# A change to a kernel

A Trainium2 kernel in Tile for eight cores. Each change is traced through the code before it is run; then its result is given, and at the end why.

## The inputs

From the reference program:

~~~python
D_MODEL = 1024
BATCH = 1
SEQ = 512
DEPTH = 1
ATTN_HEAD_DIM = 64
ATTN_Q_HEADS = 16
ATTN_KV_HEADS = 2
ATTN_GROUP = ATTN_Q_HEADS // ATTN_KV_HEADS
ATTN_WIDTH = ATTN_Q_HEADS * ATTN_HEAD_DIM
ATTN_KV_WIDTH = ATTN_KV_HEADS * ATTN_HEAD_DIM
WINDOW = 128
ATTN_BLOCK = 128
HGRN_EXPAND = 128
HGRN_HEADS = D_MODEL // HGRN_EXPAND
HGRN_K = HGRN_EXPAND
HGRN_V = D_MODEL // HGRN_HEADS
HGRN_KEY_WIDTH = HGRN_HEADS * HGRN_K
HGRN_WIDTH = HGRN_HEADS * HGRN_V
CHUNK = 64
FFN_HIDDEN = -(-(8 * D_MODEL) // (3 * 256)) * 256
EPS = 1e-6
NEG_INF = -1e30
IN_SPLITS = (ATTN_WIDTH, ATTN_KV_WIDTH, ATTN_KV_WIDTH,
             HGRN_KEY_WIDTH, HGRN_KEY_WIDTH, HGRN_WIDTH, HGRN_WIDTH,
             D_MODEL, D_MODEL)
IN_WIDTH = sum(IN_SPLITS)
kernel_name = "hybrid_swa_sink_hgrn2_gated_block"
_drawn_inputs = setup_float32
def setup_float32(seed: int = 0) -> dict:
    key = jax.random.key(0)
    ks = jax.random.split(key, 20)
    D, F = D_MODEL, FFN_HIDDEN
    nrm = lambda k, shape, fan_in: jax.random.normal(k, shape, jnp.float32) * fan_in ** -0.5
    gain = lambda k, shape: 1.0 + 0.05 * jax.random.normal(k, shape, jnp.float32)
    return {
        "x": jax.random.normal(ks[0], (BATCH, SEQ, D), jnp.float32),
        "norm_mix_g": gain(ks[1], (DEPTH, D)),
        "w_in": nrm(ks[2], (DEPTH, D, IN_WIDTH), D),
        "b_in": 0.01 * jax.random.normal(ks[3], (DEPTH, IN_WIDTH), jnp.float32),
        "attn_sinks": 0.5 * jax.random.normal(ks[4], (DEPTH, ATTN_Q_HEADS), jnp.float32),
        "hgrn_lb_logits": gain(ks[5], (DEPTH + 1, HGRN_KEY_WIDTH)),
        "hgrn_norm_g": gain(ks[6], (DEPTH, HGRN_WIDTH)),
        "w_branch_attn": nrm(ks[7], (DEPTH, ATTN_WIDTH, D), ATTN_WIDTH),
        "w_branch_hgrn": nrm(ks[8], (DEPTH, HGRN_WIDTH, D), HGRN_WIDTH),
        "w_out": nrm(ks[9], (DEPTH, D, D), D),
        "norm_ffn_g": gain(ks[10], (DEPTH, D)),
        "w_ffn_gate": nrm(ks[11], (DEPTH, D, F), D),
        "w_ffn_up": nrm(ks[12], (DEPTH, D, F), D),
        "w_ffn_down": nrm(ks[13], (DEPTH, F, D), F),
        "norm_final_g": gain(ks[14], (D,)),
    }
def setup_float32(seed=0):
    import zlib
    import numpy as np
    out = dict(_drawn_inputs(seed))
    spreads = {}
    factors = {'b_in': 5.456, 'attn_sinks': 8.0, 'hgrn_lb_logits': 8.0, 'hgrn_norm_g': 3.5}
    for name, (base, spread) in spreads.items():
        noise = np.random.default_rng([zlib.crc32(name.encode()), seed]).standard_normal(out[name].shape)
        drawn = base * np.exp(spread * noise) if base else spread * noise
        out[name] = __import__('jax').numpy.asarray(drawn.astype(out[name].dtype))
    for name, factor in factors.items():
        out[name] = (out[name] * factor).astype(out[name].dtype)
    return out
def setup_inputs():
    return {k: jnp.asarray(v).astype(jnp.bfloat16) for k, v in setup_float32(0).items()}
~~~

## The kernel

This version passes the check below.

~~~python
from concourse import mybir
import concourse.bass as bass
BF = mybir.dt.bfloat16
F32 = mybir.dt.float32
U8 = mybir.dt.uint8
ACTF = mybir.ActivationFunctionType
OP = mybir.AluOpType
AX = mybir.AxisListType
EPS = 1e-6
LNEXP = "natural_log_exp_and_others"
NEG = -1e30
def input_shard_spec():
    ax = ("core_a", "core_b", "hbm")
    return {
        "w_ffn_gate": (None, None, ax),
        "w_ffn_up": (None, None, ax),
        "w_ffn_down": (None, ax, None),
        "hgrn_lb_logits": (None, ax),
        "hgrn_norm_g": (None, ax),
        "attn_sinks": (None, ax),
        "norm_ffn_g": (None, ax),
    }
def kernel(tc, ins, outs):
    nc = tc.nc
    V, S, P, T = nc.vector, nc.scalar, nc.gpsimd, nc.tensor
    G = [list(range(8))]
    ET = mybir.EngineType
    with (
        tc.sbuf_pool(name="sb", bufs=1) as sb,
        tc.sbuf_pool(name="wk", bufs=2) as wk,
        tc.psum_pool(name="psA", bufs=6) as psA,
        tc.psum_pool(name="psB", bufs=2) as psB,
        tc.manual_schedule(engines={ET.Activation, ET.PE, ET.DVE, ET.Pool}),
    ):
        def mm_tile(name, shape=(128, 512)):
            return psA.tile(list(shape), F32, name=name, tag="mm")
        def tp_tile(name):
            return psB.tile([128, 1024], BF, name=name, tag="tp")
        pidg = nc.gpsimd.partition_id()
        xt = [sb.tile([128, 1152], BF, name=f"x{t}", tag=f"x{t}") for t in range(4)]
        xv = ins["x"][0].rearrange("(t p) d -> t p d", p=128)
        for t in range(4):
            nc.sync.dma_start(out=xt[t][:, 0:1024], in_=xv[t])
        pid = nc.sync.partition_id()
        bin_ = ins["b_in"]
        kvo = pidg // 4 * 64
        ident = sb.tile([128, 128], BF, name="ident")
        P.memset(ident[:], 0.0)
        P.affine_select(out=ident[:], in_=ident[:], compare_op=OP.not_equal, fill=1.0, base=0,
                        pattern=[[-1, 128]], channel_multiplier=1)
        rows1 = sb.tile([8, 128], BF, name="rows1")
        rows = sb.tile([11, 128], BF, name="rows")
        rowF = sb.tile([1, 128], BF, name="rowF")
        S.preload_act_table_set(LNEXP)
        S.dma_start(out=rows1[:], in_=ins["norm_mix_g"][0].rearrange("(k p) -> k p", p=128))
        S.dma_start(out=rows[9:11, :], in_=ins["hgrn_lb_logits"][:, :])
        S.dma_start(out=rows[8:9, :], in_=ins["hgrn_norm_g"][:, :])
        b6 = bin_[0, 1280:7424].rearrange("(j c) -> j c", c=1024)
        P.dma_start(out=rows[0:6, :], in_=b6[:, bass.ds(pidg * 128, 128)])
        P.dma_start(out=rows[6:7, :], in_=bin_[:, bass.ds(pidg * 128, 128)])
        P.dma_start(out=rows[7:8, :].rearrange("p (a c) -> p a c", a=2),
                    in_=bin_[:, bass.ds(kvo + 1024, 64)].unsqueeze(1).to_broadcast([1, 2, 64]))
        bv = sb.tile([128, 192], BF, name="bv")
        P.dma_start(out=bv[:, 0:128], in_=bin_[:, bass.ds(pidg * 128 + 3328, 128)].to_broadcast([128, 128]))
        P.dma_start(out=bv[:, 128:192], in_=bin_[:, bass.ds(kvo + 1152, 64)].to_broadcast([128, 64]))
        sinks = sb.tile([128, 2], BF, name="sinks")
        wi = ins["w_in"][0].rearrange("(k p) e -> p k e", p=128)
        def wslice(name, off):
            t = sb.tile([128, 8, 128], BF, name=name, tag=name)
            nc.sync.dma_start(out=t[:], in_=wi[:, :, bass.ds(pid * 128 + off, 128)])
            return t
        def colslice(name, src):
            t = sb.tile([128, 8, 128], BF, name=name)
            nc.sync.dma_start(out=t[:], in_=ins[src][0].rearrange("(k p) e -> p k e", p=128)[:, :, bass.ds(pid * 128, 128)])
            return t
        w_hf = wslice("w_hf", 2304)
        w_hq = wslice("w_hq", 1280)
        w_v = wslice("w_v", 3328)
        w_aq = wslice("w_aq", 0)
        w_kv = sb.tile([128, 8, 2, 128], BF, name="w_kv", tag="w_kv")
        nc.sync.dma_start(out=w_kv[:], in_=wi[:, :, 1024:1280].rearrange("p k (a c) -> p k a c", a=2))
        nc.sync.dma_start(out=sinks[:], in_=ins["attn_sinks"][:, :].to_broadcast([128, 2]))
        nc.sync.dma_start(out=rowF[:], in_=ins["norm_ffn_g"][:, :])
        w_hg = wslice("w_hg", 4352)
        w_gb = wslice("w_gb", 6400)
        w_ga = wslice("w_ga", 5376)
        w_bh = colslice("w_bh", "w_branch_hgrn")
        w_ba = colslice("w_ba", "w_branch_attn")
        xc = sb.tile([128, 4, 128], BF, name="xc")
        nc.sync.dma_start(out=xc[:], in_=ins["x"][0].rearrange("(t p) d -> p t d", p=128)[:, :, bass.ds(pid * 128, 128)])
        w_o = colslice("w_o", "w_out")
        w_g = sb.tile([128, 8, 352], BF, name="w_g")
        w_u = sb.tile([128, 8, 352], BF, name="w_u")
        w_d = sb.tile([128, 3, 1024], BF, name="w_d")
        gfin = sb.tile([64, 256], BF, name="gfin")
        nc.sync.dma_start(out=w_g[:], in_=ins["w_ffn_gate"][0].rearrange("(k p) e -> p k e", p=128))
        nc.sync.dma_start(out=w_u[:], in_=ins["w_ffn_up"][0].rearrange("(k p) e -> p k e", p=128))
        nc.sync.dma_start(out=w_d[:, 0:2, :], in_=ins["w_ffn_down"][0][0:256, :].rearrange("(m p) d -> p m d", p=128))
        nc.sync.dma_start(out=w_d[0:96, 2, :], in_=ins["w_ffn_down"][0][256:352, :])
        nc.sync.dma_start(out=gfin[:], in_=ins["norm_final_g"][:].rearrange("(j f) -> j f", j=4)
                          .unsqueeze(0).to_broadcast([16, 4, 256]))
        warm = sb.tile([128, 512], BF, name="warm")
        V.memset(warm[:], 0.0)
        eps = sb.tile([128, 1], F32, name="eps")
        V.memset(eps[:], EPS)
        wps = mm_tile("wps")
        for i in range(5):
            T.matmul(wps[:], lhsT=warm[:, 0:128], rhs=warm[:], start=True, stop=True)
        kz = sb.tile([128, 2, 512], BF, name="kz", tag="kz")
        V.memset(kz[:], 0.0)
        va = sb.tile([128, 4, 2, 128], BF, name="va", tag="va")
        V.memset(va[:], 0.0)
        ones_m = sb.tile([128, 128], BF, name="ones_m")
        V.memset(ones_m[:], 1.0)
        oneD = sb.tile([128, 128], BF, name="oneD")
        V.memset(oneD[:], 1.0 / 128)
        kvg = pidg // 4 * 64
        rmask = sb.tile([128, 8, 64], F32, name="rmask")
        P.memset(rmask[:], 1.0)
        P.memset(rmask[:, :, 0:1], 0.0)
        v2 = sb.tile([128, 4, 2, 128], BF, name="v2")
        P.memset(v2[:], 0.0)
        aT = sb.tile([128, 4, 128], BF, name="aT")
        P.memset(aT[:], 0.0)
        bvh = sb.tile([128, 64], BF, name="bvh")
        cm = sb.tile([128, 128], BF, name="cm")
        P.memset(cm[:], 1.0)
        P.affine_select(out=cm[:], in_=cm[:], compare_op=OP.is_ge, fill=0.0, base=0,
                        pattern=[[1, 128]], channel_multiplier=-1)
        P.memset(cm[0:64, 64:128], 0.0)
        cmu = sb.tile([128, 4, 128], U8, name="cmu")
        P.tensor_copy(cmu[:], cm[:].unsqueeze(1).to_broadcast([128, 4, 128]))
        g1 = sb.tile([128, 8], F32, name="g1")
        uT = sb.tile([128, 8, 512], BF, name="uT")
        ssq = sb.tile([128, 4], F32, name="ssq")
        rst = sb.tile([128, 4], F32, name="rst")
        dg = sb.tile([128, 4, 128], BF, name="dg")
        rb = sb.tile([128, 512], F32, name="rb")
        rbb = sb.tile([128, 512], BF, name="rbb")
        vec1_ps = mm_tile("vec_ps")
        T.matmul(vec1_ps[:, 0:8], lhsT=rows1[:], rhs=ident[0:8, 0:8], start=True, stop=True)
        tpx = [(psB if q < 2 else psA).tile([128, 2, 512], BF, name="tpx", tag="tp" if q < 2 else "mm")
               for q in range(4)]
        def sq(eng, t):
            j = wk.tile([128, 1024], BF, name="j")
            if eng is S:
                S.activation(j[:], xt[t][:, 0:1024], ACTF.Square, accum_out=ssq[:, t:t + 1])
            else:
                V.scalar_tensor_tensor(j[:], xt[t][:, 0:1024], 1.0, xt[t][:, 0:1024], OP.mult, OP.mult,
                                       accum_out=ssq[:, t:t + 1])
        def xT(t):
            for k in KORD:
                T.transpose(tpx[k // 2][:, k % 2, 128 * t:128 * t + 128], xt[t][:, 128 * k:128 * k + 128], ident[:])
        def evac(k, eng):
            if eng is S:
                S.activation(uT[:, k, :], tpx[k // 2][:, k % 2, :], ACTF.Copy, scale=g1[:, k:k + 1])
            else:
                V.tensor_scalar(uT[:, k, :], tpx[k // 2][:, k % 2, :], g1[:, k:k + 1], None, OP.mult)
        KORD = (2, 3, 0, 1, 6, 7, 4, 5)
        KHF = (2, 3, 0, 1, 6, 4, 7, 5)
        sq(S, 0)
        V.tensor_copy(g1[:], vec1_ps[:, 0:8])
        sq(V, 1)
        sq(S, 2)
        sq(V, 3)
        for t in range(4):
            xT(t)
        vec_ps = mm_tile("vec_ps")
        T.matmul(vec_ps[:, 0:11], lhsT=rows[:], rhs=ident[0:11, 0:11], start=True, stop=True)
        evac(2, S)
        evac(3, S)
        evac(0, V)
        evac(1, V)
        S.activation(rst[:], ssq[:], ACTF.Ln, bias=eps[:], scale=1.0 / 1024)
        S.activation(rst[:], rst[:], ACTF.Exp, scale=-0.5)
        vec = sb.tile([128, 11], F32, name="vec")
        V.tensor_copy(vec[:], vec_ps[:, 0:11])
        dd = sb.tile([128, 2], F32, name="dd")
        V.tensor_tensor(dd[:, 0:1], vec[:, 9:10], vec[:, 10:11], OP.subtract)
        V.tensor_tensor(dd[:, 1:2], vec[:, 10:11], vec[:, 9:10], OP.subtract)
        for t in (0, 1):
            V.tensor_scalar(dg[:, t, :], ident[:], rst[:, t:t + 1], None, OP.mult)
        for t in (2, 3):
            S.activation(dg[:, t, :], ident[:], ACTF.Copy, scale=rst[:, t:t + 1])
        evac(4, V)
        evac(6, S)
        evac(5, V)
        S.activation(dd[:], dd[:], ACTF.Exp, scale=-1.0)
        evac(7, S)
        S.activation(dd[:], dd[:], ACTF.Ln, bias=1.0)
        p_hf = mm_tile("p_hf")
        rb_ps = mm_tile("rb_ps")
        for i, k in enumerate(KHF):
            T.matmul(p_hf[:], lhsT=w_hf[:, k, :], rhs=uT[:, k, :], start=(i == 0), stop=(i == 7))
            if i == 4:
                for t in range(4):
                    T.matmul(rb_ps[:, 128 * t:128 * t + 128], lhsT=ones_m[:], rhs=dg[:, t, :], start=True, stop=True)
        S.activation(rb[:], rb_ps[:], ACTF.Copy)
        lbs = sb.tile([128, 2], F32, name="lbs")
        S.activation(lbs[:], dd[:], ACTF.Exp, scale=-1.0)
        S.activation(rbb[:], rb_ps[:], ACTF.Copy)
        lb, omlb = lbs[:, 0:1], lbs[:, 1:2]
        b_hq = vec[:, 0:1]
        b_aq, b_k = vec[:, 6:7], vec[:, 7:8]
        nvec = sb.tile([128, 6], F32, name="nvec")
        V.tensor_scalar(nvec[:], vec[:, 0:6], -1.0, None, OP.mult)
        hb = sb.tile([128, 6], F32, name="hb")
        V.tensor_scalar(hb[:], vec[:, 0:6], 0.5, None, OP.mult)
        ng2 = sb.tile([128, 1], F32, name="ng2")
        V.tensor_scalar(ng2[:], vec[:, 8:9], 0.5, None, OP.mult)
        def sigmoid(out, e, src, neg_bias):
            S.activation(e, src, ACTF.Exp, bias=neg_bias, scale=-1.0)
            S.activation(e, e, ACTF.Ln, bias=1.0)
            S.activation(out, e, ACTF.Exp, scale=-1.0)
        uNt = [sb.tile([128, 1152], BF, name=f"un{q}", tag=f"x{q}") for q in range(4)]
        uN = [uNt[k // 2][:, 512 * (k % 2):512 * (k % 2) + 512] for k in range(8)]
        nomlb = sb.tile([128, 1], F32, name="nomlb")
        t_hf = sb.tile([128, 512], F32, name="t_hf", tag="b")
        V.tensor_tensor(t_hf[:], p_hf[:], rb[:], OP.mult)
        P.tensor_tensor(uN[6], uT[:, 6, :], rbb[:], OP.mult)
        P.tensor_tensor(uN[7], uT[:, 7, :], rbb[:], OP.mult)
        p_hq = mm_tile("p_hq")
        for k in range(8):
            T.matmul(p_hq[:], lhsT=w_hq[:, k, :], rhs=uT[:, k, :], start=(k == 0), stop=(k == 7))
        sig = sb.tile([128, 512], F32, name="sig", tag="sig")
        sigmoid(sig[:], t_hf[:], t_hf[:], nvec[:, 1:2])
        V.tensor_scalar(nomlb[:], omlb, -1.0, None, OP.mult)
        for k in range(4):
            V.tensor_tensor(uN[k], uT[:, k, :], rbb[:], OP.mult)
        logf = sb.tile([128, 512], F32, name="logf", tag="logf")
        S.activation(logf[:], sig[:], ACTF.Ln, bias=lb, scale=omlb)
        kk_ = sb.tile([128, 512], BF, name="kk", tag="kk")
        P.tensor_scalar(kk_[:], sig[:], nomlb[:], omlb, OP.mult, OP.add)
        t_hq = sb.tile([128, 512], F32, name="t_hq", tag="d")
        V.tensor_tensor(t_hq[:], p_hq[:], rb[:], OP.mult)
        sq_ = sb.tile([128, 512], F32, name="sq", tag="sq")
        sigmoid(sq_[:], sq_[:], t_hq[:], nvec[:, 0:1])
        V.tensor_tensor(uN[4], uT[:, 4, :], rbb[:], OP.mult)
        V.tensor_tensor(uN[5], uT[:, 5, :], rbb[:], OP.mult)
        def proj(name, w, ks=range(8), ps=None):
            if ps is None:
                ps = mm_tile(name)
            for k in ks:
                T.matmul(ps[:], lhsT=w(k), rhs=uN[k], start=(k == 0), stop=(k == 7))
            return ps
        p_vh = mm_tile("p_vh")
        for t in range(4):
            for k in range(8):
                T.matmul(p_vh[:, 128 * t:128 * t + 128], lhsT=uT[:, k, 128 * t:128 * t + 128], rhs=w_v[:, k, :],
                         start=(k == 0), stop=(k == 7))
        vh = sb.tile([128, 4, 128], BF, name="vh")
        def vh_cp(t):
            V.scalar_tensor_tensor(vh[:, t, :], p_vh[:, 128 * t:128 * t + 128], rst[:, t:t + 1], bv[:, 0:128],
                                   OP.mult, OP.add)
        b = sb.tile([128, 512], F32, name="b", tag="b")
        V.tensor_tensor_scan(b[:], rmask[:].rearrange("p a c -> p (a c)"), logf[:], 0.0, OP.mult, OP.add)
        b3 = b[:].rearrange("p (c s) -> p c s", s=64)
        d = sb.tile([128, 8, 64], F32, name="dd_", tag="kz2")
        V.tensor_tensor(d[:], b3, b3[:, :, 31:32].to_broadcast([128, 8, 64]), OP.subtract)
        df = d[:].rearrange("p c s -> p (c s)")
        al = sb.tile([128, 7], F32, name="al")
        V.tensor_tensor(al[:].unsqueeze(2), d[:, 0:7, 63:64], b3[:, 1:8, 31:32], OP.add)
        E1 = sb.tile([128, 512], BF, name="E1", tag="E1")
        E2 = sb.tile([128, 512], BF, name="E2", tag="E2")
        S.activation(E2[:], df, ACTF.Exp, scale=-1.0)
        S.activation(E1[:], df, ACTF.Exp)
        S.activation(al[:], al[:], ACTF.Exp)
        vh_cp(0)
        vh_cp(1)
        kt = sb.tile([128, 512], BF, name="kt")
        qt = sb.tile([128, 512], BF, name="qt")
        V.tensor_tensor(kt[:], kk_[:], E2[:], OP.mult)
        vh_cp(2)
        vh_cp(3)
        w_k = sb.tile([128, 8, 2, 64], BF, name="w_k", tag="w_k")
        w_va = sb.tile([128, 8, 64], BF, name="w_va")
        P.tensor_copy(w_k[:, :, 0, :], w_kv[:, :, 0, bass.ds(kvg, 64)])
        P.tensor_copy(w_k[:, :, 1, :], w_kv[:, :, 0, bass.ds(kvg, 64)])
        P.tensor_copy(v2[0:64, :, 0, :], vh[0:64])
        P.tensor_copy(v2[64:128, :, 1, :], vh[64:128])
        P.tensor_copy(w_va[:], w_kv[:, :, 1, bass.ds(kvg, 64)])
        qs = sb.tile([128, 512], BF, name="qs", tag="qs")
        p_aq = proj("p_aq", lambda k: w_aq[:, k, :])
        wk_ = lambda k: w_k[:, k, :, :].rearrange("p a c -> p (a c)")
        p_k = proj("p_k", wk_, range(3))
        V.scalar_tensor_tensor(qs[:], t_hq[:], b_hq, sq_[:], OP.add, OP.mult)
        kTt = sb.tile([128, 4, 128], BF, name="kTt")
        tp = tp_tile("tpk")
        for p in range(4):
            T.transpose(tp[:, 128 * p:128 * p + 128], kt[:, 128 * p:128 * p + 128], ident[:])
        proj("p_k", wk_, range(3, 6), p_k)
        V.tensor_copy(kTt[:].rearrange("p a c -> p (a c)"), tp[:, 0:512])
        V.tensor_tensor(qt[:], qs[:], E1[:], OP.mult)
        qa = sb.tile([128, 512], BF, name="qa")
        S.activation(qa[:], p_aq[:], ACTF.Identity, bias=b_aq)
        amask = sb.tile([128, 2, 256], BF, name="amask")
        P.memset(amask[:], 0.0)
        P.affine_select(out=amask[:], in_=amask[:], compare_op=OP.is_ge, fill=NEG, base=-1,
                        pattern=[[0, 2], [1, 256]], channel_multiplier=-1)
        P.affine_select(out=amask[:], in_=amask[:], compare_op=OP.is_ge, fill=NEG, base=128,
                        pattern=[[0, 2], [-1, 256]], channel_multiplier=1)
        amask0 = sb.tile([128, 2, 160], BF, name="amask0")
        P.memset(amask0[:], NEG)
        P.tensor_copy(amask0[:, :, 32:160], amask[:, :, 128:256])
        for am in (amask, amask0):
            P.tensor_scalar(am[:, :, 0], sinks[:], 8.0, None, OP.mult)
        oneH = sb.tile([128, 2, 128], BF, name="oneH")
        P.memset(oneH[:], 0.0)
        for hd in range(2):
            P.memset(oneH[:, hd, 64 * hd:64 * hd + 64], 1.0)
        pp = {n: sb.tile([128, 2, 256], BF, name=f"pp{n}") for n in range(4)}
        P.memset(pp[0][:, :, 0:96], 0.0)
        vp = sb.tile([128, 3, 2, 128], BF, name="vp")
        P.tensor_scalar(bvh[:], bv[:, 128:192], 0.5, None, OP.mult)
        selj = sb.tile([128, 4, 16, 4], BF, name="selj")
        sele = sb.tile([128, 2, 16, 4], BF, name="sele")
        bsum = sb.tile([64, 16, 4], F32, name="bsum")
        idf = sb.tile([128, 16], F32, name="idf")
        i4 = sb.tile([64, 16], F32, name="i4")
        sg = sb.tile([128, 512], BF, name="sg")
        gF = sb.tile([128, 1], F32, name="gF")
        ya_t = sb.tile([128, 512], BF, name="ya_t")
        yh = sb.tile([128, 512], BF, name="yh")
        t1 = sb.tile([128, 512], F32, name="t1", tag="sq")
        sga = sb.tile([128, 512], BF, name="sga")
        sgb = sb.tile([128, 512], BF, name="sgb")
        St = sb.tile([128, 7, 128], BF, name="St")
        Tc = sb.tile([128, 7, 128], F32, name="Tc")
        py, po, U, sc, pT, pvs = {}, {}, {}, {}, {}, {}
        def a_score(n):
            k0 = 32 if n == 0 else 1
            nk = 160 if n == 0 else 256
            pss = mm_tile("pss")
            s_ = pss[:, 0:2 * nk].rearrange("p (h k) -> p h k", h=2)
            am = amask0 if n == 0 else amask
            T.matmul(s_[:, :, 0:k0], lhsT=ident[:], rhs=am[:, :, 0:k0], start=True, stop=True)
            T.matmul(s_[:, :, k0:nk], lhsT=ident[:], rhs=am[:, :, k0:nk], start=True, stop=False)
            T.matmul(s_[:, :, k0:nk], lhsT=qa[:, 128 * n:128 * n + 128],
                     rhs=kz[:, :, 128 * (n + 1) - nk + k0:128 * (n + 1)], start=False, stop=True)
            sc[n] = s_
        def a_exp(n):
            nk = 160 if n == 0 else 256
            mx = wk.tile([128, 2], F32, name="mx", bufs=4)
            V.tensor_reduce(mx[:], sc[n], AX.X, OP.max)
            nm = wk.tile([128, 2], F32, name="nm", bufs=4)
            V.tensor_scalar(nm[:], mx[:], -0.125, None, OP.mult)
            for hd in range(2):
                S.activation(pp[n][:, hd, 256 - nk:256], sc[n][:, hd, :], ACTF.Exp, bias=nm[:, hd:hd + 1], scale=0.125)
        def a_tr(n, eng=None):
            tpp = tp_tile("tpp")
            for hd in range(2):
                for kb in range(2):
                    T.transpose(tpp[:, 256 * hd + 128 * kb:256 * hd + 128 * kb + 128],
                                pp[n][:, hd, 128 * kb:128 * kb + 128], ident[:])
            pT[n] = wk.tile([128, 2, 2, 128], BF, name="pT", bufs=4)
            pf = pT[n][:].rearrange("p a b c -> p (a b c)")
            if eng is None:
                V.tensor_copy(pf, tpp[:, 0:512])
            else:
                S.activation(pf, tpp[:, 0:512], ACTF.Copy)
        def a_pv(n):
            h, i0 = n // 2, 128 * (n % 2)
            if n % 2 == 0:
                py[h] = mm_tile("py")
            terms = [(va[:, n, hd, :], hd, 1) for hd in range(2)]
            if n > 0:
                terms += [(vp[:, n - 1, hd, :], hd, 0) for hd in range(2)]
            for i, (v_, hd, kb) in enumerate(terms):
                T.matmul(py[h][:, i0:i0 + 128], lhsT=v_, rhs=pT[n][:, hd, kb, :],
                         start=(i == 0), stop=(i == len(terms) - 1))
            for i in range(4):
                T.matmul(py[h][:, 256 + i0:256 + i0 + 128], lhsT=oneH[:, i // 2, :], rhs=pT[n][:, i // 2, i % 2, :],
                         start=(i == 0), stop=(i == 3))
        def a_norm(h):
            rl = wk.tile([128, 256], F32, name="rl")
            S.activation(rl[:], py[h][:, 256:512], ACTF.Ln)
            S.activation(rl[:], rl[:], ACTF.Exp, scale=-1.0)
            V.tensor_tensor(ya_t[:, 256 * h:256 * h + 256], py[h][:, 0:256], rl[:], OP.mult)
        def va_mm():
            pva = pvs[0] = mm_tile("p_va")
            for t in range(4):
                for k in range(8):
                    T.matmul(pva[:, 64 * t:64 * t + 64], lhsT=uN[k][:, 128 * t:128 * t + 128], rhs=w_va[:, k, :],
                             start=(k == 0), stop=(k == 7))
        def va_cp():
            V.scalar_tensor_tensor(va[:, :, 0, 0:64], pvs[0][:, 0:256].rearrange("p (t c) -> p t c", t=4), 0.5,
                                   bvh[:].unsqueeze(1).to_broadcast([128, 4, 64]), OP.mult, OP.add)
            P.tensor_copy(va[:, :, 1, 64:128], va[:, :, 0, 0:64])
            P.tensor_copy(vp[:], va[:, 0:3])
            P.memset(vp[0:1], 0.0)
        def u_mm(i):
            U[i] = mm_tile("U")
            for p in (2 * i, 2 * i + 1):
                T.matmul(U[i][:, 256 * (p % 2):256 * (p % 2) + 256], lhsT=kTt[:, p, :],
                         rhs=v2[:, p, :, :].rearrange("p a c -> p (a c)"), start=True, stop=True)
        def state(c):
            uc = U[c // 4][:, 128 * (c % 4):128 * (c % 4) + 128]
            if c == 0:
                V.tensor_copy(Tc[:, 0, :], uc)
            else:
                V.scalar_tensor_tensor(Tc[:, c, :], Tc[:, c - 1, :], al[:, c - 1:c], uc, OP.mult, OP.add)
        def state_s(c):
            S.activation(St[:, c, :], Tc[:, c, :], ACTF.Copy, scale=al[:, c:c + 1])
        osq, lr = {}, {}
        def h_out(h):
            po[h] = mm_tile("po")
            for p in (2 * h, 2 * h + 1):
                o0 = 128 * (p % 2)
                T.matmul(po[h][:, o0:o0 + 128], lhsT=vh[:, p, :], rhs=aT[:, p, :], start=True, stop=False)
                for e in range(2):
                    c = 2 * p + e
                    if c == 0:
                        continue
                    T.matmul(po[h][:, o0 + 64 * e:o0 + 64 * e + 64], lhsT=St[:, c - 1, :],
                             rhs=qt[:, 64 * c:64 * c + 64], start=False, stop=(e == 1))
            osq[h] = wk.tile([128, 256], BF, name="osq")
            S.activation(osq[h][:], po[h][:, 0:256], ACTF.Square)
        def h_norm(h):
            sl = slice(256 * h, 256 * h + 256)
            pm = mm_tile("pm")
            T.matmul(pm[:, 0:256], lhsT=oneD[:], rhs=osq[h][:], start=True, stop=True)
            lr = wk.tile([128, 256], F32, name="lr")
            S.activation(lr[:], pm[:, 0:256], ACTF.Ln, bias=eps[:])
            S.activation(lr[:], lr[:], ACTF.Exp, scale=-0.5)
            V.scalar_tensor_tensor(t1[:, sl], po[h][:, 0:256], ng2[:], lr[:], OP.mult, OP.mult)
            V.tensor_tensor(yh[:, sl], t1[:, sl], sg[:, sl], OP.mult)
        Ya = [sb.tile([128, 8, 256], BF, name=f"Ya{h}") for h in range(2)]
        Yh = [sb.tile([128, 8, 256], BF, name=f"Yh{h}") for h in range(2)]
        Mg = [sb.tile([128, 8, n], BF, name=f"Mg{h}") for h, n in enumerate((128, 128, 128, 128))]
        Hg = [sb.tile([128, 8, n], BF, name=f"Hg{h}") for h, n in enumerate((128, 128, 128, 128))]
        Sg = sb.tile([128, 512], BF, name="Sg")
        Rc = [sb.tile([128, 1152], BF, name=f"Rc{t}") for t in range(3)]
        Rc3 = [sb.tile([128, n], BF, name=f"Rc3{i}") for i, n in enumerate((640, 512))]
        Fo = [sb.tile([64, 8, 256], BF, name=f"Fo{t}") for t in range(4)]
        P.memset(Sg[:], 0.0)
        shared = [y[:] for y in (*Ya, *Yh, *Mg, *Hg, Sg, *Rc, *Rc3, *Fo)]
        with tc.collective(replica_groups=G, shared_outs=shared, sems=22) as cc:
            si = iter(cc.sems)
            def bcast(dst, src, sync=None, **kw):
                s = next(si)
                inc = cc.remote_dma_broadcast_einops(dst, src, remote_sem=s, **kw)
                cc.wait_inc(s, inc, acquire=[dst if sync is None else sync])
            AGP = "R p f -> S p R f"
            w_gb_ = lambda k: w_gb[:, k, :]
            w_ga_ = lambda k: w_ga[:, k, :]
            w_hg_ = lambda k: w_hg[:, k, :]
            ps_a = mm_tile("ps_a")
            for p in range(4):
                T.matmul(ps_a[:, 128 * p:128 * p + 128], lhsT=kt[:, 128 * p:128 * p + 128],
                         rhs=qt[:, 128 * p:128 * p + 128], start=True, stop=True)
            proj("p_k", wk_, range(6, 8), p_k)
            V.copy_predicated(aT[:].rearrange("p a c -> p (a c)"), cmu[:].rearrange("p a c -> p (a c)"), ps_a[:])
            u_mm(0)
            u_mm(1)
            S.activation(kz[0:64, 0, :], p_k[0:64, :], ACTF.Identity, bias=b_k[0:64, :])
            S.activation(kz[64:128, 1, :], p_k[64:128, :], ACTF.Identity, bias=b_k[64:128, :])
            for c in range(4):
                state(c)
                state_s(c)
            va_mm()
            va_cp()
            a_score(0)
            a_exp(0)
            p_hg = proj("p_hg", w_hg_, range(4))
            a_score(1)
            for c in range(4, 7):
                state(c)
                state_s(c)
            a_exp(1)
            proj("p_hg", w_hg_, range(4, 8), p_hg)
            h_out(0)
            a_score(2)
            a_exp(2)
            sgf = sb.tile([128, 512], F32, name="sgf", tag="b")
            sigmoid(sg[:], sgf[:], p_hg[:], nvec[:, 3:4])
            a_score(3)
            a_tr(0)
            h_out(1)
            a_tr(1)
            h_norm(0)
            bcast(Yh[0][:], yh[:, 0:256], repeat=AGP)
            a_exp(3)
            p_gb = proj("p_g", w_gb_, range(0, 2))
            a_pv(0)
            a_pv(1)
            a_tr(2, S)
            h_norm(1)
            bcast(Yh[1][:], yh[:, 256:512], repeat=AGP)
            proj("p_g", w_gb_, range(2, 4), p_gb)
            a_norm(0)
            bcast(Ya[0][:], ya_t[:, 0:256], repeat=AGP)
            a_tr(3)
            a_pv(2)
            proj("p_g", w_gb_, range(4, 6), p_gb)
            a_pv(3)
            a_norm(1)
            bcast(Ya[1][:], ya_t[:, 256:512], repeat=AGP)
            proj("p_g", w_gb_, range(6, 8), p_gb)
            gF_ps = tp_tile("gF_ps")[:, 0:2]
            T.transpose(gF_ps[:, 0:1], rowF[:], ident[0:1, 0:1])
            V.tensor_copy(gF[:], gF_ps[:, 0:1])
            V.tensor_reduce(idf[:], ident[:].rearrange("p (r a) -> p a r", a=16), AX.X, OP.add)
            V.tensor_reduce(i4[:], ident[0:64, 0:64].rearrange("p (a j) -> p a j", j=4), AX.X, OP.add)
            V.memset(selj[:], 0.0)
            for j in range(4):
                V.tensor_copy(selj[:, j, :, j:j + 1], idf[:].unsqueeze(2))
            V.tensor_copy(bsum[:], i4[:].unsqueeze(2).to_broadcast([64, 16, 4]))
            for o in range(2):
                V.tensor_copy(sele[:, o, :, :], ident[:].rearrange("p (j o a) -> p a j o", o=2, a=16)[:, :, :, o])
            S.preload_act_table_set("exp_and_others")
            S.activation(sgb[:], p_gb[:], ACTF.Tanh, bias=hb[:, 5:6], scale=0.5)
            p_ga = proj("p_g", w_ga_)
            S.activation(sga[:], p_ga[:], ACTF.Tanh, bias=hb[:, 4:5], scale=0.5)
            S.preload_act_table_set(LNEXP)
            mT = sb.tile([128, 512], BF, name="mT", tag="qs")
            PCS = ((0, 128), (128, 128), (256, 128), (384, 128))
            def keep_warm(n):
                ps = psB.tile([128, 512], F32, name="wps", tag="tp")
                for _ in range(n):
                    T.matmul(ps[:], lhsT=warm[:, 0:128], rhs=warm[:], start=True, stop=True)
            def branch(w, src, o, n):
                pb = mm_tile("pb")
                for r in range(8):
                    T.matmul(pb[:, 0:n], lhsT=w[:, r, :], rhs=src[:, r, o:o + n], start=(r == 0), stop=(r == 7))
                return pb
            def merge(i):
                lo, n = PCS[i]
                sl = slice(lo, lo + n)
                pa = branch(w_ba, Ya[lo // 256], lo % 256, n)
                t_a = wk.tile([128, 256], F32, name="t_a")
                V.scalar_tensor_tensor(t_a[:, 0:n], sga[:, sl], 1.0, pa[:, 0:n], OP.add, OP.mult)
                pb = branch(w_bh, Yh[lo // 256], lo % 256, n)
                t_b = wk.tile([128, 256], F32, name="t_b")
                V.scalar_tensor_tensor(t_b[:, 0:n], sgb[:, sl], 1.0, pb[:, 0:n], OP.add, OP.mult)
                V.tensor_tensor(mT[:, sl], t_a[:, 0:n], t_b[:, 0:n], OP.add)
                bcast(Mg[i][:], mT[:, sl], repeat=AGP)
            hT = sb.tile([128, 512], BF, name="hT", tag="E1")
            hgT = sb.tile([128, 512], BF, name="hgT", tag="E2")
            rh = sb.tile([128, 512], F32, name="rh", tag="sig")
            hsq = sb.tile([128, 512], BF, name="hsq", tag="kk")
            def h_mm(i):
                lo, n = PCS[i]
                sl = slice(lo, lo + n)
                ph = mm_tile("ph")
                for a in range(n // 128):
                    T.matmul(ph[:, 128 * a:128 * a + 128], lhsT=xc[:, lo // 128 + a, :], rhs=ident[:],
                             start=(a == 0), stop=False, skip_group_check=True)
                for r in range(8):
                    T.matmul(ph[:, 0:n], lhsT=w_o[:, r, :], rhs=Mg[i][:, r, :], start=False, stop=(r == 7),
                             skip_group_check=True)
                V.tensor_scalar(hgT[:, sl], ph[:, 0:n], gF[:], None, OP.mult)
                bcast(Hg[i][:], hgT[:, sl], repeat=AGP)
                S.activation(hsq[:, sl], ph[:, 0:n], ACTF.Square)
                S.activation(hT[:, sl], ph[:, 0:n], ACTF.Copy)
            def h_stat():
                pst = psB.tile([128, 512], F32, name="pst", tag="tp")
                T.matmul(pst[:], lhsT=ones_m[:], rhs=hsq[:], start=True, stop=True)
                srow = sb.tile([1, 512], BF, name="srow")
                V.tensor_copy(srow[:, 0:256], pst[0:1, 0:256])
                V.tensor_copy(srow[:, 256:512], pst[0:1, 256:512])
                bcast(Sg[0:8, :], srow[:], repeat="R p f -> S (R p) f", sync=Sg[:])
            zT = sb.tile([128, 3, 512], BF, name="zT", tag="w_kv")
            MS = (128, 128, 96)
            def ffn_mm(i, m):
                n = PCS[i][1]
                pgu = mm_tile("pgu")
                for e, w in enumerate((w_g, w_u)):
                    for r in range(8):
                        T.matmul(pgu[0:MS[m], n * e:n * e + n], lhsT=w[:, r, 128 * m:128 * m + MS[m]], rhs=Hg[i][:, r, :],
                                 start=(r == 0), stop=(r == 7))
                return pgu
            def rstd_h():
                pr_ = psB.tile([128, 512], F32, name="pr", tag="tp")
                T.matmul(pr_[:], lhsT=ones_m[:], rhs=Sg[:], start=True, stop=True)
                S.activation(rh[:], pr_[:], ACTF.Ln, bias=eps[:], scale=1.0 / 1024)
                S.activation(rh[:], rh[:], ACTF.Exp, scale=-0.5)
            ab_tags = iter(("d", "logf", "b", "kz", "va", "kz2") * 2)
            def ffn_scale(i, m, pgu):
                lo, n = PCS[i]
                pm_ = MS[m]
                tag = next(ab_tags)
                ab = sb.tile([128, 2, 256], F32, name="ab", tag=tag)
                V.tensor_tensor(ab[0:pm_, :, 0:n], pgu[0:pm_, 0:2 * n].rearrange("p (e c) -> p e c", e=2),
                                rh[0:pm_, lo:lo + n].unsqueeze(1).to_broadcast([pm_, 2, n]), OP.mult)
                return ab
            def ffn_act(i, m, ab):
                lo, n = PCS[i]
                pm_ = MS[m]
                s1_ = wk.tile([128, 256], BF, name="s1_", bufs=3)
                S.activation(s1_[0:pm_, 0:n], ab[0:pm_, 0, 0:n], ACTF.Silu)
                V.tensor_tensor(zT[0:pm_, m, lo:lo + n], s1_[0:pm_, 0:n], ab[0:pm_, 1, 0:n], OP.mult)
            pays = [sb.tile([128, 1152], BF, name="pay", tag=f"x{t}") for t in range(4)]
            def hxt(h):
                tph = tp_tile("tph")
                for i in range(2):
                    T.transpose(tph[:, 128 * i:128 * i + 128], hT[:, 256 * h + 128 * i:256 * h + 128 * i + 128], ident[:])
                for i in range(2):
                    V.tensor_copy(pays[2 * h + i][:, 0:128], tph[:, 128 * i:128 * i + 128])
            A2A = "R (S a) f -> S (R a) f"
            def down(t):
                pay = pays[t]
                blocks = ((0, 512), (512, 512)) if t < 3 else ((0, 512), (512, 256), (768, 256))
                for i, (c0, cn) in enumerate(blocks):
                    ps = mm_tile("pd")
                    for m in range(3):
                        T.matmul(ps[:, 0:cn], lhsT=zT[0:MS[m], m, 128 * t:128 * t + 128],
                                 rhs=w_d[0:MS[m], m, c0:c0 + cn], start=(m == 0), stop=(m == 2))
                    dst = pay[:, 128 + c0:128 + c0 + cn]
                    if i % 2 == 0:
                        S.activation(dst, ps[:, 0:cn], ACTF.Copy)
                    else:
                        V.tensor_copy(dst, ps[:, 0:cn])
                    if t == 3 and i == 0:
                        bcast(Rc3[0][:], pay[:, 0:640], rearrange=A2A)
                if t < 3:
                    bcast(Rc[t][:], pay[:], rearrange=A2A)
                else:
                    bcast(Rc3[1][:], pay[:, 640:1152], rearrange=A2A)
            outv = outs[0][0].rearrange("(t r a) (j f) -> t (a j) r f", t=4, r=8, j=4)
            accs, fss = {}, {}
            def f_acc(t, js=(0, 1, 2, 3)):
                if js[0] == 0:
                    accs[t] = mm_tile("acc")
                acc = accs[t]
                if js[0] == 0:
                    own = (Rc3[0] if t == 3 else Rc[t])[:, 0:128]
                    for o in range(2):
                        T.matmul(acc[0:64, 128 * o:128 * o + 128], lhsT=sele[:, o].rearrange("p a j -> p (a j)"),
                                 rhs=own, start=(o == 0), stop=False, skip_group_check=True)
                for j in js:
                    src = Rc[t][:, 128 + 256 * j:384 + 256 * j] if t < 3 else (
                        Rc3[0][:, 128 + 256 * j:384 + 256 * j] if j < 2 else Rc3[1][:, 256 * j - 512:256 * j - 256])
                    T.matmul(acc[0:64, 0:256], lhsT=selj[:, j].rearrange("p a j -> p (a j)"), rhs=src,
                             start=False, stop=(j == 3), skip_group_check=True)
            def f_sq(t):
                acc = accs[t]
                fj = wk.tile([64, 256], BF, name="fj")
                fs = fss[t] = wk.tile([64, 1], F32, name="fs", bufs=4)
                S.activation(fj[:], acc[0:64, 0:256], ACTF.Square, accum_out=fs[:])
            def f_out(t):
                acc, fs = accs[t], fss[t]
                ptot = psB.tile([128, 512], F32, name="ptot", tag="tp")
                T.matmul(ptot[0:64, 0:1], lhsT=bsum[:].rearrange("p a c -> p (a c)"), rhs=fs[:], start=True, stop=True)
                fr = wk.tile([64, 1], F32, name="fr")
                S.activation(fr[:], ptot[0:64, 0:1], ACTF.Ln, bias=eps[0:64, :], scale=1.0 / 1024)
                S.activation(fr[:], fr[:], ACTF.Exp, scale=-0.5)
                fo = wk.tile([64, 256], BF, name="fo", bufs=4)
                V.scalar_tensor_tensor(fo[:], acc[0:64, 0:256], fr[:], gfin[:], OP.mult, OP.mult)
                bcast(Fo[t][:], fo[:], repeat=AGP)
                nc.sync.dma_start(out=outv[t], in_=Fo[t][:])
            for i in range(4):
                merge(i)
            for i in range(4):
                h_mm(i)
            pgu, abt = {}, {}
            pgu[0, 0] = ffn_mm(0, 0)
            h_stat()
            pgu[0, 1] = ffn_mm(0, 1)
            pgu[0, 2] = ffn_mm(0, 2)
            rstd_h()
            for m in range(3):
                abt[0, m] = ffn_scale(0, m, pgu[0, m])
            for m in range(3):
                pgu[1, m] = ffn_mm(1, m)
                abt[1, m] = ffn_scale(1, m, pgu[1, m])
            S.preload_act_table(ACTF.Silu)
            hxt(0)
            hxt(1)
            def gu(i, m):
                pgu[i, m] = ffn_mm(i, m)
            def sc_(i, m):
                abt[i, m] = ffn_scale(i, m, pgu[i, m])
            def act(*ms):
                for i, m in ms:
                    ffn_act(i, m, abt[i, m])
            gu(2, 0)
            act((0, 0), (0, 1), (0, 2))
            sc_(2, 0)
            gu(2, 1)
            act((1, 0), (1, 1))
            sc_(2, 1)
            gu(2, 2)
            act((1, 2), (2, 0))
            sc_(2, 2)
            down(0)
            gu(3, 0)
            act((2, 1), (2, 2))
            sc_(3, 0)
            down(1)
            gu(3, 1)
            act((3, 0),)
            sc_(3, 1)
            down(2)
            act((3, 1),)
            f_acc(0)
            f_sq(0)
            gu(3, 2)
            sc_(3, 2)
            act((3, 2),)
            S.preload_act_table_set(LNEXP)
            f_out(0)
            down(3)
            f_acc(1)
            f_sq(1)
            f_out(1)
            f_acc(2)
            f_sq(2)
            f_out(2)
            f_acc(3, (0, 1))
            f_acc(3, (2, 3))
            f_sq(3)
            f_out(3)
~~~

## The check

Each version is built for the chip and then run in the instruction-level simulator with its race detector on. The run must end, and the outputs must be finite and agree with the reference within bounds. A version can fail by a data race, a semaphore race, a deadlock, NaN or inf, wrong values, a read of memory that it has not written, or a refusal by the build. The simulator fills memory that was never written with NaN and refuses most reads of bytes that still belong to an earlier tile. Tile gives a tile its slot at its first write; tiles of one tag take their slots in the order in which the code first writes them, while other ready work may be reordered; a deadlock over slots is found when the kernel is built.

## Change 1, to the kernel above

~~~diff
--- before.py
+++ after.py
@@ -118,11 +118,8 @@
         rmask = sb.tile([128, 8, 64], F32, name="rmask")
         P.memset(rmask[:], 1.0)
         P.memset(rmask[:, :, 0:1], 0.0)
-        v2 = sb.tile([128, 4, 2, 128], BF, name="v2")
-        P.memset(v2[:], 0.0)
         aT = sb.tile([128, 4, 128], BF, name="aT")
         P.memset(aT[:], 0.0)
-        bvh = sb.tile([128, 64], BF, name="bvh")
         cm = sb.tile([128, 128], BF, name="cm")
         P.memset(cm[:], 1.0)
         P.affine_select(out=cm[:], in_=cm[:], compare_op=OP.is_ge, fill=0.0, base=0,
@@ -157,7 +154,7 @@
             else:
                 V.tensor_scalar(uT[:, k, :], tpx[k // 2][:, k % 2, :], g1[:, k:k + 1], None, OP.mult)
         KORD = (2, 3, 0, 1, 6, 7, 4, 5)
-        KHF = (2, 3, 0, 1, 6, 4, 7, 5)
+        KHF = (2, 3, 0, 1, 6, 4, 5, 7)
         sq(S, 0)
         V.tensor_copy(g1[:], vec1_ps[:, 0:8])
         sq(V, 1)
@@ -178,10 +175,25 @@
         dd = sb.tile([128, 2], F32, name="dd")
         V.tensor_tensor(dd[:, 0:1], vec[:, 9:10], vec[:, 10:11], OP.subtract)
         V.tensor_tensor(dd[:, 1:2], vec[:, 10:11], vec[:, 9:10], OP.subtract)
-        for t in (0, 1):
-            V.tensor_scalar(dg[:, t, :], ident[:], rst[:, t:t + 1], None, OP.mult)
-        for t in (2, 3):
-            S.activation(dg[:, t, :], ident[:], ACTF.Copy, scale=rst[:, t:t + 1])
+        for t in range(4):
+            P.tensor_scalar(dg[:, t, :], ident[:], rst[:, t:t + 1], None, OP.mult)
+        amask = sb.tile([128, 2, 256], BF, name="amask")
+        P.memset(amask[:], 0.0)
+        P.affine_select(out=amask[:], in_=amask[:], compare_op=OP.is_ge, fill=NEG, base=-1,
+                        pattern=[[0, 2], [1, 256]], channel_multiplier=-1)
+        P.affine_select(out=amask[:], in_=amask[:], compare_op=OP.is_ge, fill=NEG, base=128,
+                        pattern=[[0, 2], [-1, 256]], channel_multiplier=1)
+        amask0 = sb.tile([128, 2, 160], BF, name="amask0")
+        P.memset(amask0[:], NEG)
+        P.tensor_copy(amask0[:, :, 32:160], amask[:, :, 128:256])
+        oneH = sb.tile([128, 2, 128], BF, name="oneH")
+        P.memset(oneH[:], 0.0)
+        for hd in range(2):
+            P.memset(oneH[:, hd, 64 * hd:64 * hd + 64], 1.0)
+        pp = {n: sb.tile([128, 2, 256], BF, name=f"pp{n}") for n in range(4)}
+        P.memset(pp[0][:, :, 0:96], 0.0)
+        bvh = sb.tile([128, 64], BF, name="bvh")
+        P.tensor_scalar(bvh[:], bv[:, 128:192], 0.5, None, OP.mult)
         evac(4, V)
         evac(6, S)
         evac(5, V)
@@ -192,7 +204,7 @@
         rb_ps = mm_tile("rb_ps")
         for i, k in enumerate(KHF):
             T.matmul(p_hf[:], lhsT=w_hf[:, k, :], rhs=uT[:, k, :], start=(i == 0), stop=(i == 7))
-            if i == 4:
+            if i == 5:
                 for t in range(4):
                     T.matmul(rb_ps[:, 128 * t:128 * t + 128], lhsT=ones_m[:], rhs=dg[:, t, :], start=True, stop=True)
         S.activation(rb[:], rb_ps[:], ACTF.Copy)
@@ -270,48 +282,29 @@
         kt = sb.tile([128, 512], BF, name="kt")
         qt = sb.tile([128, 512], BF, name="qt")
         V.tensor_tensor(kt[:], kk_[:], E2[:], OP.mult)
-        vh_cp(2)
-        vh_cp(3)
         w_k = sb.tile([128, 8, 2, 64], BF, name="w_k", tag="w_k")
         w_va = sb.tile([128, 8, 64], BF, name="w_va")
         P.tensor_copy(w_k[:, :, 0, :], w_kv[:, :, 0, bass.ds(kvg, 64)])
         P.tensor_copy(w_k[:, :, 1, :], w_kv[:, :, 0, bass.ds(kvg, 64)])
-        P.tensor_copy(v2[0:64, :, 0, :], vh[0:64])
-        P.tensor_copy(v2[64:128, :, 1, :], vh[64:128])
         P.tensor_copy(w_va[:], w_kv[:, :, 1, bass.ds(kvg, 64)])
+        for am in (amask, amask0):
+            P.tensor_scalar(am[:, :, 0], sinks[:], 8.0, None, OP.mult)
         qs = sb.tile([128, 512], BF, name="qs", tag="qs")
         p_aq = proj("p_aq", lambda k: w_aq[:, k, :])
         wk_ = lambda k: w_k[:, k, :, :].rearrange("p a c -> p (a c)")
-        p_k = proj("p_k", wk_, range(3))
-        V.scalar_tensor_tensor(qs[:], t_hq[:], b_hq, sq_[:], OP.add, OP.mult)
+        p_k = proj("p_k", wk_, range(2))
         kTt = sb.tile([128, 4, 128], BF, name="kTt")
         tp = tp_tile("tpk")
         for p in range(4):
             T.transpose(tp[:, 128 * p:128 * p + 128], kt[:, 128 * p:128 * p + 128], ident[:])
-        proj("p_k", wk_, range(3, 6), p_k)
+        vh_cp(2)
         V.tensor_copy(kTt[:].rearrange("p a c -> p (a c)"), tp[:, 0:512])
+        vh_cp(3)
+        V.scalar_tensor_tensor(qs[:], t_hq[:], b_hq, sq_[:], OP.add, OP.mult)
         V.tensor_tensor(qt[:], qs[:], E1[:], OP.mult)
         qa = sb.tile([128, 512], BF, name="qa")
         S.activation(qa[:], p_aq[:], ACTF.Identity, bias=b_aq)
-        amask = sb.tile([128, 2, 256], BF, name="amask")
-        P.memset(amask[:], 0.0)
-        P.affine_select(out=amask[:], in_=amask[:], compare_op=OP.is_ge, fill=NEG, base=-1,
-                        pattern=[[0, 2], [1, 256]], channel_multiplier=-1)
-        P.affine_select(out=amask[:], in_=amask[:], compare_op=OP.is_ge, fill=NEG, base=128,
-                        pattern=[[0, 2], [-1, 256]], channel_multiplier=1)
-        amask0 = sb.tile([128, 2, 160], BF, name="amask0")
-        P.memset(amask0[:], NEG)
-        P.tensor_copy(amask0[:, :, 32:160], amask[:, :, 128:256])
-        for am in (amask, amask0):
-            P.tensor_scalar(am[:, :, 0], sinks[:], 8.0, None, OP.mult)
-        oneH = sb.tile([128, 2, 128], BF, name="oneH")
-        P.memset(oneH[:], 0.0)
-        for hd in range(2):
-            P.memset(oneH[:, hd, 64 * hd:64 * hd + 64], 1.0)
-        pp = {n: sb.tile([128, 2, 256], BF, name=f"pp{n}") for n in range(4)}
-        P.memset(pp[0][:, :, 0:96], 0.0)
         vp = sb.tile([128, 3, 2, 128], BF, name="vp")
-        P.tensor_scalar(bvh[:], bv[:, 128:192], 0.5, None, OP.mult)
         selj = sb.tile([128, 4, 16, 4], BF, name="selj")
         sele = sb.tile([128, 2, 16, 4], BF, name="sele")
         bsum = sb.tile([64, 16, 4], F32, name="bsum")
@@ -389,12 +382,14 @@
             P.tensor_copy(vp[:], va[:, 0:3])
             P.memset(vp[0:1], 0.0)
         def u_mm(i):
-            U[i] = mm_tile("U")
+            if i == 0:
+                U[0], U[1] = mm_tile("U"), mm_tile("U")
             for p in (2 * i, 2 * i + 1):
-                T.matmul(U[i][:, 256 * (p % 2):256 * (p % 2) + 256], lhsT=kTt[:, p, :],
-                         rhs=v2[:, p, :, :].rearrange("p a c -> p (a c)"), start=True, stop=True)
+                for e in range(2):
+                    T.matmul(U[e][:, 128 * p:128 * p + 128], lhsT=kTt[64 * e:64 * e + 64, p, :],
+                             rhs=vh[64 * e:64 * e + 64, p, :], start=True, stop=True)
         def state(c):
-            uc = U[c // 4][:, 128 * (c % 4):128 * (c % 4) + 128]
+            uc = U[c % 2][:, 128 * (c // 2):128 * (c // 2) + 128]
             if c == 0:
                 V.tensor_copy(Tc[:, 0, :], uc)
             else:
@@ -415,14 +410,15 @@
                              rhs=qt[:, 64 * c:64 * c + 64], start=False, stop=(e == 1))
             osq[h] = wk.tile([128, 256], BF, name="osq")
             S.activation(osq[h][:], po[h][:, 0:256], ACTF.Square)
+        def h_stat1(h):
+            pm = mm_tile("pm")
+            T.matmul(pm[:, 0:256], lhsT=oneD[:], rhs=osq[h][:], start=True, stop=True)
+            lr[h] = wk.tile([128, 256], F32, name="lr")
+            S.activation(lr[h][:], pm[:, 0:256], ACTF.Ln, bias=eps[:])
+            S.activation(lr[h][:], lr[h][:], ACTF.Exp, scale=-0.5)
         def h_norm(h):
             sl = slice(256 * h, 256 * h + 256)
-            pm = mm_tile("pm")
-            T.matmul(pm[:, 0:256], lhsT=oneD[:], rhs=osq[h][:], start=True, stop=True)
-            lr = wk.tile([128, 256], F32, name="lr")
-            S.activation(lr[:], pm[:, 0:256], ACTF.Ln, bias=eps[:])
-            S.activation(lr[:], lr[:], ACTF.Exp, scale=-0.5)
-            V.scalar_tensor_tensor(t1[:, sl], po[h][:, 0:256], ng2[:], lr[:], OP.mult, OP.mult)
+            V.scalar_tensor_tensor(t1[:, sl], po[h][:, 0:256], ng2[:], lr[h][:], OP.mult, OP.mult)
             V.tensor_tensor(yh[:, sl], t1[:, sl], sg[:, sl], OP.mult)
         Ya = [sb.tile([128, 8, 256], BF, name=f"Ya{h}") for h in range(2)]
         Yh = [sb.tile([128, 8, 256], BF, name=f"Yh{h}") for h in range(2)]
@@ -444,44 +440,51 @@
             w_gb_ = lambda k: w_gb[:, k, :]
             w_ga_ = lambda k: w_ga[:, k, :]
             w_hg_ = lambda k: w_hg[:, k, :]
+            proj("p_k", wk_, range(2, 4), p_k)
+            u_mm(0)
+            proj("p_k", wk_, range(4, 6), p_k)
+            u_mm(1)
+            proj("p_k", wk_, range(6, 8), p_k)
+            for c in range(3):
+                state(c)
+                state_s(c)
+            S.activation(kz[0:64, 0, :], p_k[0:64, :], ACTF.Identity, bias=b_k[0:64, :])
+            S.activation(kz[64:128, 1, :], p_k[64:128, :], ACTF.Identity, bias=b_k[64:128, :])
+            for c in range(3, 7):
+                state(c)
             ps_a = mm_tile("ps_a")
             for p in range(4):
                 T.matmul(ps_a[:, 128 * p:128 * p + 128], lhsT=kt[:, 128 * p:128 * p + 128],
                          rhs=qt[:, 128 * p:128 * p + 128], start=True, stop=True)
-            proj("p_k", wk_, range(6, 8), p_k)
             V.copy_predicated(aT[:].rearrange("p a c -> p (a c)"), cmu[:].rearrange("p a c -> p (a c)"), ps_a[:])
-            u_mm(0)
-            u_mm(1)
-            S.activation(kz[0:64, 0, :], p_k[0:64, :], ACTF.Identity, bias=b_k[0:64, :])
-            S.activation(kz[64:128, 1, :], p_k[64:128, :], ACTF.Identity, bias=b_k[64:128, :])
-            for c in range(4):
-                state(c)
-                state_s(c)
             va_mm()
-            va_cp()
             a_score(0)
             a_exp(0)
+            a_score(1)
             p_hg = proj("p_hg", w_hg_, range(4))
-            a_score(1)
-            for c in range(4, 7):
-                state(c)
+            for c in range(3, 7):
                 state_s(c)
+            va_cp()
             a_exp(1)
-            proj("p_hg", w_hg_, range(4, 8), p_hg)
             h_out(0)
             a_score(2)
+            proj("p_hg", w_hg_, range(4, 8), p_hg)
+            sgf = sb.tile([128, 512], F32, name="sgf", tag="b")
             a_exp(2)
-            sgf = sb.tile([128, 512], F32, name="sgf", tag="b")
-            sigmoid(sg[:], sgf[:], p_hg[:], nvec[:, 3:4])
             a_score(3)
+            h_out(1)
+            S.activation(sgf[:], p_hg[:], ACTF.Exp, bias=nvec[:, 3:4], scale=-1.0)
             a_tr(0)
-            h_out(1)
+            h_stat1(0)
+            a_exp(3)
+            S.activation(sgf[:], sgf[:], ACTF.Ln, bias=1.0)
+            S.activation(sg[:], sgf[:], ACTF.Exp, scale=-1.0)
             a_tr(1)
+            h_stat1(1)
             h_norm(0)
             bcast(Yh[0][:], yh[:, 0:256], repeat=AGP)
-            a_exp(3)
+            a_pv(0)
             p_gb = proj("p_g", w_gb_, range(0, 2))
-            a_pv(0)
             a_pv(1)
             a_tr(2, S)
             h_norm(1)
~~~

### Trace

1. Hunks in order.
 - a: `v2` and its memset go; `bvh` is created later.
 - b: `KHF` ends in 5, 7.
 - c: the `dg` scaling goes from DVE and ACT to Pool; `amask`, `amask0`, `oneH`, `pp`, `bvh` are built earlier on Pool.
 - d: the `rb_ps` matmuls are issued at `i == 5`.
 - e: the `v2` copies go, the sink columns are written after `w_va`, `vh_cp(2)`, `vh_cp(3)` and `qs` move, the `p_k` split changes.
 - f: `u_mm` uses 64-row operands and two banks; `state` indexes `U[c % 2]`.
 - g: `h_norm` loses its statistics to `h_stat1`, with `lr[h]`.
 - h: the collective section is reordered on PE, DVE and ACT (tag `mm`, 6 slots; tag `tp`, 2 slots).

2. `KHF = (2, 3, 0, 1, 6, 4, 5, 7)` still names 0 to 7 once; `start` is at i=0, `stop` at i=7. Each `uT[:, k, :]` is written by an `evac(k)` issued before the loop. At i=5 the four `dg` matmuls write `rb_ps`, another bank than `p_hf`, so the open group keeps its bits. This closes.

3. Can Pool's `dg` stall in a circle? `P.tensor_scalar(dg[:, t, :], ident[:], rst[:, t:t + 1], ...)` waits on ACT's `rst` Exp, which needs `ssq` from ACT and DVE and sits behind `evac(2, S)`, `evac(3, S)`. Those need PE transposes and `g1`. None waits on the Pool instructions from `dg` on. PE then waits on `dg`; Pool's next items are masks and `bvh`, and only later `uN[6]`, which needs `rbb` from `rb_ps`. No cycle. Operands are SBUF only, which GpSimd needs, and an fp32 `[128, 1]` pointer scalar on bf16 data is a plain elementwise form.

4. Do the moved masks keep their writers? `amask0[:, :, 32:160]` copies `amask[:, :, 128:256]`, complete after both selects. Sink columns are column 0 of each, outside that copied range, and are written before `a_score(0)` in code. `sinks` arrives on the sync queue and Tile waits on it. `bvh` reads `bv[:, 128:192]`, loaded by a Pool-issued DMA earlier. `pp[0][:, :, 0:96]` is zeroed before `a_tr(0)`; `a_exp(0)` fills 96:256. All bytes have writers.

5. Does the new `U` hold the right product? Old: chunk c=2p+e, rows 64e to 64e+63 of `kTt` against the same rows of `vh`, the other half being zeros. New: `kTt[64 * e:64 * e + 64, p, :]` with `vh[64 * e:64 * e + 64, p, :]` into `U[e][:, 128 * p:128 * p + 128]`. Reads: c=0 takes U[0] columns 0:128; c=3 takes U[1] 128:256; c=6 takes U[0] 384:512. With p=c//2 and e=c%2 all match. The sum over 64 rows equals the old sum minus exact zeros.

6. Are the half-height operands legal? Both start at partition 0 or 64, equal for the two operands, and the Trainium skill (TensorE page) allows row positions 0/32/64/96 matched to the operands' start. The output starts at PSUM partition 0 with 128 columns, 512 bytes, one bank.

7. Can row tiles 0 and 64 collide in PSUM? The Trainium skill (PSUM page) says different row tiles may not write one bank together, and Tile gives only queue order there. Trips p=0..3: e=0 writes always hit U[0], e=1 always U[1]; `mm_tile("U")` twice gives two live tiles, hence two banks. No bank sees both tiles while `U` lives. `start=True` clears bits of earlier columns, but each is a finished single matmul, so data stay. The `p_k` pieces between use a third bank.

8. Does anything read `vh` or `kTt` too early? `u_mm(0)` needs `vh_cp(0)`, `vh_cp(1)`; `u_mm(1)` needs `vh_cp(2)`, `vh_cp(3)`. DVE order: `kt`, `vh_cp(2)`, `kTt` copy, `vh_cp(3)`, `qs`, `qt`. The `kTt` copy waits on transposes that PE issues after `p_k` 0 and 1, before any `U`. Nothing earlier on DVE needs `U`.

9. `mm` slots, six. At `U`: `p_vh`, `p_aq`, `p_k`, U0, U1 make five; `ps_a` is the sixth. `p_vh` frees at `vh_cp(3)`, `p_aq` at `qa`. `p_va` and `pss0` then bring `p_k`, U0, U1, `ps_a`, `p_va`, `pss0`: six. `pss1` waits on any release: ACT's `kz` frees `p_k` and DVE's state(6) frees U0, both fed by PE work already issued. ACT order `state_s(0..2)`, `kz` waits on DVE only for states 0 to 2, and on PE's `p_k` matmuls.

10. Next: `p_hg`, `po0`, `pss2`. Even with `p_va`, `pss0`, `pss1` live that is six. `pss3` waits for `va_cp` or the exps of 0 and 1, all behind PE items already issued. `po1` reads St[3..6]; ACT writes these before `a_exp(1)`, and DVE made Tc[3..6] before `copy_predicated`. `po1` gives at most `p_hg`, `po0`, `pss2`, `pss3`, `po1` once `pss1` is freed.

11. `pm0`: `pss2` may still live, making six with `p_hg`, `po0`, `pss3`, `po1`. `pm1` then needs one release: ACT's `a_exp(2)` exps and the `sgf` Exp free `pss2` and `p_hg`, before anything on ACT that waits on `pm1`. Is `po0` held in a ring? `h_norm(0)` on DVE waits on `lr[0]` and `sg`. ACT reaches `sg` after the `a_exp(3)` exps, whose `nm` DVE computes before `a_tr(1)`'s copy. That copy follows PE transposes placed before `pm1`. No ring. `py0` and `p_g` follow with `pss3`, `pm0`, `po0` released.

12. `tp` slots: tpk, tpp0, tpp1, tpp2. The third waits on tpk's copy, the fourth on tpp0's; both readers come earlier in DVE order. Wk tiles: two `lr`, two `osq`, bufs 2; no third. `sgf` on tag `b` follows `b`, whose last readers are `d` and `al`.

13. `h_norm(0)` and `h_norm(1)` find `lr[h]` filled by `h_stat1(h)` called earlier; `lr = {}` exists. `a_pv(0)` needs `pT[0]`, `va` and, for n=1, `vp`; `va_cp` is issued well before, and its Pool copies precede the first broadcast. Broadcast order and count are unchanged, so the 22 semaphores match. `aT` cross-chunk blocks stay zero through `cmu`.

14. Weighing: every slot, order and index suspicion closed. The riskiest new access is the 64-row matmul pair; `U[e][:, 128 * p:128 * p + 128]`, keeping each row tile in its own bank, closes it. The forecast is a pass, with residual risk in how the builder takes the half-height operands.

Verdict before the run: it passes the check (chance of passing: 84 in 100).

### Result

The version passed the check.

## Why change 1 passed

A near version failed with a data race:

~~~text
concourse.bass_interp.WorkerRaceCondition: Worker process crashed during simulation: 1 (exit code 1), 2 (exit code 1), 3 (exit code 1), 4 (exit code 1), 5 (exit code 1), 6 (exit code 1), 7 (exit code 1), 8 (exit code 1)
[cut]
~~~

From that version to this one:

~~~diff
--- before.py
+++ after.py
@@ -383,12 +383,12 @@
             P.memset(vp[0:1], 0.0)
         def u_mm(i):
-            U[i] = mm_tile("U")
+            if i == 0:
+                U[0], U[1] = mm_tile("U"), mm_tile("U")
             for p in (2 * i, 2 * i + 1):
                 for e in range(2):
-                    c0 = 256 * (p % 2) + 128 * e
-                    T.matmul(U[i][:, c0:c0 + 128], lhsT=kTt[64 * e:64 * e + 64, p, :],
+                    T.matmul(U[e][:, 128 * p:128 * p + 128], lhsT=kTt[64 * e:64 * e + 64, p, :],
                              rhs=vh[64 * e:64 * e + 64, p, :], start=True, stop=True)
         def state(c):
-            uc = U[c // 4][:, 128 * (c % 4):128 * (c % 4) + 128]
+            uc = U[c % 2][:, 128 * (c // 2):128 * (c // 2) + 128]
             if c == 0:
                 V.tensor_copy(Tc[:, 0, :], uc)
~~~

The version holds because each row tile has a PSUM bank of its own. Splitting the product over 64 rows, `lhsT=kTt[64 * e:64 * e + 64, p, :]`, puts e=0 on the row tile that starts at partition 0 and e=1 on the one that starts at 64. The PSUM page of the Trainium skill states the deciding rule: different row tiles may not access one bank at the same time, and software must order them. Tile gives two TensorE instructions queue order only.

`U[0], U[1] = mm_tile("U"), mm_tile("U")` makes two live tiles, so two banks, and `U[e][:, 128 * p:128 * p + 128]` sends each row tile to its own. The reader follows with `U[c % 2]` and column `128 * (c // 2)`.

The near version wrote `U[i][:, c0:c0 + 128]` with `c0 = 256 * (p % 2) + 128 * e`, so both row tiles wrote one bank in consecutive matmuls. Its run ended in `WorkerRaceCondition` on the workers listed, 1 to 8. The message as printed is cut and names no pair; the likely pair is an e=0 and an e=1 matmul into one `U[i]`. The bank assignment and the matching index in `state` are the only things that differ. The full-height matmuls on `v2` in the kernel before the change had a single row tile, so the hazard did not arise.

The trace in hindsight. The forecast was right. Step 7 decided it: it raised the row-tile collision, named the rule and closed it with the two `U` tiles; the near version's failure bears that out. Step 5's index map recounts correctly for c=0, 3 and 6.

Step 12 is false in "tpk, tpp0, tpp1, tpp2": `a_tr(3)` also takes a `tp` slot, so the attention part has five such tiles, tpp3 waiting on the copy of tpp1. Step 14's "every slot, order and index suspicion closed" is therefore too wide.

The pass settles the doubt of step 14 about how the builder takes the half-height operands, and the slot chains of steps 9 to 12 at build. It settles nothing about the chip.

To carry over. When a matmul is split into row tiles by the start partition of its operands, check that matmuls of different row tiles in one tiling mode do not write the same PSUM bank and quadrant without a wait or an explicit drain between them, since disjoint columns of one bank do not separate them.
